# A change to a kernel

A Trainium2 kernel in raw Bass. Each change is traced through the code before it is run; then its result is given, and at the end why.

## The inputs

From the reference program:

~~~python
D_MODEL = 1024
BATCH = 1
SEQ = 1024
DEPTH = 1
DEC_BATCH = 8
DEC_SEQ = 16
PAST_LEN = 512
CHUNK = 64
N_MEM = 256
FOX_HEAD_DIM = 64
FOX_HEADS = D_MODEL // 128
FOX_WIDTH = FOX_HEADS * FOX_HEAD_DIM
POOL_WINDOWS = (2, 4, 8, 16)
POOL_GROUPS = 4
POOL_WIDTH = D_MODEL // 2
POOL_GROUP_DIM = POOL_WIDTH // POOL_GROUPS
POOL_HIST = 15
MEM_HEADS = 4
MEM_WIDTH = D_MODEL // 2
MEM_HEAD_DIM = MEM_WIDTH // MEM_HEADS
N_BRANCH = 3
D_FF = 4 * D_MODEL
Q_BLOCK = 128
EPS = 1e-6
FORGET_BIAS = 2.0
SPLIT_SIZES = (FOX_WIDTH, FOX_WIDTH, FOX_WIDTH, FOX_HEADS, POOL_WIDTH, MEM_WIDTH, N_BRANCH * D_MODEL)
IN_DIM = 3 * FOX_WIDTH + FOX_HEADS + POOL_WIDTH + MEM_WIDTH + N_BRANCH * D_MODEL
kernel_name = 'fox_pool_memory_hybrid_stream_step'
_drawn_inputs = setup_inputs
def setup_inputs(seed: int = 0) -> dict:
    key = jax.random.key(seed)
    ks = jax.random.split(key, 24)
    def nrm(k, shape, scale=1.0):
        return scale * jax.random.normal(k, shape, jnp.float32)
    D = D_MODEL
    return {
        'x_prompt': nrm(ks[0], (BATCH, SEQ, D)),
        'x_sample': nrm(ks[1], (DEC_BATCH, DEC_SEQ, D)),
        'mem_prompt': nrm(ks[2], (BATCH, N_MEM, D)),
        'cache_fox_k': nrm(ks[3], (DEPTH, DEC_BATCH, PAST_LEN, FOX_HEADS, FOX_HEAD_DIM)),
        'cache_fox_v': nrm(ks[4], (DEPTH, DEC_BATCH, PAST_LEN, FOX_HEADS, FOX_HEAD_DIM)),
        'cache_fox_logf': jax.nn.log_sigmoid(FORGET_BIAS + nrm(ks[5], (DEPTH, DEC_BATCH, PAST_LEN, FOX_HEADS), 0.5)),
        'cache_pool': nrm(ks[6], (DEPTH, DEC_BATCH, POOL_HIST, POOL_WIDTH)),
        'cache_mem_k': nrm(ks[7], (DEPTH, DEC_BATCH, N_MEM, MEM_HEADS, MEM_HEAD_DIM)),
        'cache_mem_v': nrm(ks[8], (DEPTH, DEC_BATCH, N_MEM, MEM_HEADS, MEM_HEAD_DIM)),
        'g_attn': 1.0 + nrm(ks[9], (DEPTH, D), 0.1),
        'w_in': nrm(ks[10], (DEPTH, D, IN_DIM), D ** -0.5),
        'b_f': FORGET_BIAS + nrm(ks[11], (DEPTH, FOX_HEADS), 0.1),
        'w_pool': nrm(ks[12], (DEPTH, POOL_GROUPS, POOL_GROUP_DIM, POOL_GROUP_DIM), POOL_GROUP_DIM ** -0.5),
        's_pool': 1.0 + nrm(ks[13], (DEPTH, POOL_WIDTH), 0.1),
        'g_mem': 1.0 + nrm(ks[14], (DEPTH, D), 0.1),
        'w_mkv': nrm(ks[15], (DEPTH, D, 2 * MEM_WIDTH), D ** -0.5),
        'w_br_fox': nrm(ks[16], (DEPTH, FOX_WIDTH, D), FOX_WIDTH ** -0.5),
        'w_br_pool': nrm(ks[17], (DEPTH, POOL_WIDTH, D), POOL_WIDTH ** -0.5),
        'w_br_mem': nrm(ks[18], (DEPTH, MEM_WIDTH, D), MEM_WIDTH ** -0.5),
        'w_out': nrm(ks[19], (DEPTH, D, D), D ** -0.5),
        'g_mlp': 1.0 + nrm(ks[20], (DEPTH, D), 0.1),
        'w_up': nrm(ks[21], (DEPTH, D, D_FF), D ** -0.5),
        'w_down': nrm(ks[22], (DEPTH, D_FF, D), D_FF ** -0.5),
        'g_final': 1.0 + nrm(ks[23], (D,), 0.1),
    }
def setup_inputs(seed=0):
    import zlib
    import numpy as np
    out = dict(_drawn_inputs(seed))
    spreads = {}
    factors = {}
    for name, (base, spread) in spreads.items():
        noise = np.random.default_rng([zlib.crc32(name.encode()), seed]).standard_normal(out[name].shape)
        drawn = base * np.exp(spread * noise) if base else spread * noise
        out[name] = __import__('jax').numpy.asarray(drawn.astype(out[name].dtype))
    for name, factor in factors.items():
        out[name] = (out[name] * factor).astype(out[name].dtype)
    return out
~~~

## The kernel

This version passes the check below. Parts that the changes do not touch are left out, as marked.

~~~python
from contextlib import ExitStack
from dataclasses import dataclass
import concourse.bass as bass
from concourse import mybir
ALU = mybir.AluOpType
ACT = mybir.ActivationFunctionType
F32 = mybir.dt.float32
F32R = mybir.dt.float32r
AX_X = mybir.AxisListType.X
P = 128
BIG = 2.0 ** 127
EPS = 1e-6
# ... lines 13 to 23 left out
def encoder_program(nc, x_prompt, x_sample, mem_prompt, cache_fox_k, cache_fox_v, cache_fox_logf, cache_pool,
# ... lines 25 to 29 left out
    SEQ = x_prompt.shape[1]
    NB, NQ = x_sample.shape[0], x_sample.shape[1]
    PAST = cache_fox_k.shape[2]
    FH, FD = cache_fox_k.shape[3], cache_fox_k.shape[4]
# ... lines 34 to 39 left out
    KT = D // P
    BT = FW // P
    QT = SEQ // P
    NT = QT + 1
    T = NT * P
    TB = T // 3
    MT = NMEM // P
    ST = PAST // P
# ... lines 48 to 79 left out
    def add(kind, i, j=0, src=None, kt=KT, blocks=3, halves=None, hi=0, c=-1):
        last = plan[-1] if plan else None
# ... lines 82 to 177 left out
    with ExitStack() as ctx:
        def sem(name):
            return ctx.enter_context(nc.semaphore(name))
        ps = ctx.enter_context(nc.psum_tensor("ps", [P, 8, 512], F32))
        BASE = (nc.sbuf_base + 31) // 32 * 32
        SIZE = 229120
        ctx.enter_context(nc.sbuf_tensor("map", [P, SIZE // 4], F32))
        def tensor(name, shape, at, dt=F32):
            size = 4
            for n in shape[1:]:
                size *= n
            assert at % 32 == 0 and at + size <= SIZE, (name, at, size)
            return nc.alloc_sbuf_tensor_at(name, shape, dt, offset=BASE + at)
# ... lines 191 to 195 left out
        A_AT, X_AT, W_AT = 0, 8 * KT * T, 8 * KT * T + 8 * BT * T
        C_AT = W_AT + 6 * 4 * KT * P
        A = parts("act", [P, KT, T], A_AT)
        X = parts("branch", [P, BT, T], X_AT)
        x_raw = tensor("branch_raw", [P, BT, T], X_AT + 4 * BT * T)
        w_raw = [tensor(f"w_raw{k}", [P, KT, P], W_AT + 4096 * k) for k in range(2)]
        W = [parts(f"w{k}", [P, KT, P], W_AT + 8192 + 8192 * k) for k in range(2)]
# ... lines 203 to 209 stand in the diff
        g_col = tensor("g_col", [P, KT], C_AT + 1728)
        cnt_col = tensor("cnt_col", [P, 16], C_AT + 1760)
# ... lines 212 to 218 stand in the diff
        x_in = [tensor(f"x_in{k}", [P, D], R_AT + 4096 * k) for k in range(4)]
        xs = [tensor(f"xs{k}", [P, D], R_AT + 16384 + 4096 * k) for k in range(3)]
        x_sq = tensor("x_sq", [P, D], R_AT + 28672)
        g_x = tensor("g_x", [P, D], R_AT + 32768)
        g_m = tensor("g_m", [P, D], R_AT + 36864)
        ME = [tensor(f"memn_{x}", [P, KT, NMEM], X_AT + 4 * T * (2 + BT * n), F32R) for n, x in enumerate(("hi", "lo"))]
        f_x, f_e, f_nl = [tensor(f"f_{n}", [FH, T], R2_AT + 4608 * k) for k, n in enumerate(("x", "e", "nl"))]
        f_zero = tensor("f_zero", [NB * FH, SEQ], R2_AT + 13824)
        f_c = tensor("f_c", [FH, SEQ], R2_AT + 17920)
        f_cs = tensor("f_cs", [NB * FH, PAST + NQ], R2_AT + 22016)
# ... lines 229 to 235 stand in the diff
        UL = P // NB * 2
        UW = 16 + SEQ + NB * UL
        u_t = [tensor(f"u{k}", [P, UW], R_AT + 5184 * k if k else R3_AT + 5120) for k in range(3)]
        pooled = tensor("pooled", [P, T], R_AT + 15552)
# ... lines 240 to 244 left out
        fp = [tensor(f"fox_p{k}", [P, SEQ], R_AT + (4096 * k if k < 2 else 77312)) for k in range(3)]
        fpt = parts("fox_pt", [P, QT, 2 * P], R_AT + 8192)
        negc = tensor("fox_negc", [P, 2, SEQ], R_AT + 24576)
        fo = tensor("fox_o", [P, SEQ], R_AT + 32768)
        gate0 = tensor("gate0", [P, T], R_AT + 36864)
        prod0 = [tensor(f"prod0{k}", [P, TB], R_AT + 41472 + 1536 * k) for k in range(2)]
# ... lines 251 to 256 stand in the diff
        tok_q = [tensor(f"tok_q{k}", [P, 3, P], R3_AT + 1920 + 1536 * k) for k in range(2)]
        kst = [tensor(f"kst{k}", [P, NMEM], R2_AT + 32768 + 1024 * k) for k in range(2)]
        QS = parts("qs", [P, BT, P], R3_AT + 5120)
        KS = parts("ks", [P, BT, P], R3_AT + 9216)
        sf = dict(kraw=tensor("foxs_kraw", [P, ST, 512], R_AT), kt=parts("foxs_kt", [P, 4, ST * P + NQ], R_AT + 8192),
# ... lines 262 to 268 stand in the diff
        mv_raw = tensor("mem_v_raw", [P, MT, 512], R_AT + 4096)
        mk = parts("mem_k", [P, MH, NMEM], R_AT + 8192)
        mv = parts("mem_v", [P, MT, 512], R_AT + 16384)
        mq_raw = [tensor(f"mem_q_raw{k}", [P, SEQ], R_AT + 24576 + 4096 * k) for k in range(2)]
        mq = [parts(f"mem_q{k}", [P, SEQ], R_AT + 32768 + 8192 * k) for k in range(2)]
        mp = [tensor(f"mem_p{k}", [P, NMEM], R_AT + (49152 + 1024 * k if k < 2 else 71680)) for k in range(3)]
        mpt = parts("mem_pt", [P, MT, 2 * P], R_AT + 51200)
        mo = [tensor(f"mem_o{k}", [P, SEQ], R_AT + 55296 + 4096 * k) for k in range(2)]
        mqs_raw = tensor("mqs_raw", [P, BT, P], R_AT + 63488)
        MQS = parts("mqs", [P, BT, P], R_AT + 65536)
# ... lines 279 to 285 stand in the diff
        gate2 = tensor("gate2", [P, T], R_AT + 4 * 7 * T)
        prod1 = [tensor(f"prod1{k}", [P, TB], R3_AT + 6144 + 1536 * k) for k in range(2)]
        prev = [tensor(f"prev{k}", [P, TB], R3_AT + 9216 + 1536 * k) for k in range(3)]
        M = parts("merge", [P, KT, T], R_AT)
        H = tensor("h", [P, KT, T], X_AT)
        E_AT = R_AT + 8 * KT * T
        xtok = [tensor(f"xtok{k}", [P, NT, P], E_AT + 4608 * k) for k in range(2)]
        acc = tensor("h_acc", [P, T], E_AT + 9216)
        sq = [tensor(f"h_sq{k}", [P, TB], E_AT + 13824 + 1536 * k) for k in range(2)]
        ones = tensor("ones", [P, P], E_AT + 16896)
# ... lines 296 to 322 left out
        tok_stored = [sem(f"tok_stored{k}") for k in range(NTOK)]
        kst_stored = sem("kst_stored")
        at_s = group("at", "s_over", "s_read", "negmax", "exp", "recip", "p_ready", "t_over", "pt_hi", "pt_lo",
# ... lines 326 to 332 stand in the diff
        me = group("mem", "in", "hi", "lo", "q_in0", "q_in1", "q_hi", "q_lo")
        xr = group("refill", "in", "hi", "lo")
        ou = group("out", "xtok_in0", "xtok_in1", "turned", "x", "hg_hi", "hg_lo", "sq", "acc", "summed",
                   "rooted", "rstd")
        ff = group("ffn", "a", "hi", "lo")
# ... lines 338 to 346 left out
        def cols(j):
            return slice(j * TB, (j + 1) * TB)
# ... lines 349 to 375 left out
        def split_hi(act, c):
# ... lines 377 to 382 left out
            nc.scalar.activation(W[c % 2][0][:, 0:kt, :], w_raw[c % 2][:, 0:kt, :], ACT.Copy).then_inc(w_hi[c % 2], 1)
        def split_lo(dve, c):
# ... lines 385 to 388 left out
            nc.vector.tensor_tensor(W[c % 2][1][:, 0:kt, :], w_raw[c % 2][:, 0:kt, :],
                                    W[c % 2][0][:, 0:kt, :].bitcast(F32), ALU.subtract).then_inc(w_lo[c % 2], 1)
        UNITS, PAIRS = 16 * BT, 8 * BT
# ... lines 392 to 397 stand in the diff
            return u[:, 16 + SEQ:UW].rearrange("p (b t) -> p b t", b=NB)
        def mix_bank(n):
            return ps[:, (0, 1, 4)[n % 3], 0:TB]
        def norm_tile(t):
            if t < NT:
                return A, slice(t * P, (t + 1) * P), g_x, (xp_rows[:, t, :] if t < QT else xs_rows)
            return ME, slice((t - NT) * P, (t - NT + 1) * P), g_m, mem_rows[:, t - NT, :]
# ... lines 405 to 424 left out
        samples = [Samples(sf, True, ST, FH, QS, 0, heads_flat(cache_fox_k), heads_flat(cache_fox_v)),
                   Samples(sm, False, MT, MH, MQS, NB, heads_flat(cache_mem_k), heads_flat(cache_mem_v))]
        M_SCALE = MD ** -0.5
        block = ctx.enter_context(nc.Block())
        @block.sync
        def _(sp):
# ... lines 431 to 573 left out
            def load_xtok(n):
# ... lines 575 to 578 left out
                cs = slice(n * P, (n + 1) * P)
# ... lines 580 to 589 left out
            for s in plan[FIRST:]:
                for x in range(s.halves):
# ... lines 592 to 614 left out
                    if s.kind in ("memturn", "kturn", "vturn") or s.kind == "qm" and x % 2:
# ... lines 616 to 619 left out
                        cs = slice(s.i * P, (s.i + 1) * P)
                        if s.kind == "memturn":
                            cs = slice(s.i // 2 * P, (s.i // 2 + 1) * P)
                            sp.dma_start((mv_out if s.i % 2 else mk_out)[:, :, cs], buf[:, 0:MT, :]).then_inc(stored, 16)
                        elif s.kind == "qm":
                            sp.dma_start(mem_q[:, s.i, cols(j)], buf[:].rearrange("p t c -> p (t c)")).then_inc(stored, 16)
                        else:
                            big, rest = (kp_out, ks_out) if s.kind == "kturn" else (vp_out, vs_out)
                            tiles = min(3, QT - 3 * j)
                            sp.dma_start(big[:, 3 * j:3 * j + tiles, cs], buf[:, 0:tiles, :]).then_inc(stored, 16)
                            if j == 2:
                                sp.dma_start(rest[:, cs], buf[:, 2, :]).then_inc(stored, 16)
                    if s.kind == "br" and s.i < 2:
# ... lines 633 to 638 left out
                        sp.dma_start(merged[s.i, s.j, :, cols(x)], src[:]).then_inc(prod_stored[i % 2], 16)
# ... lines 640 to 650 left out
            for t in range(NT):
                sp.wait_ge(fin["y"], t + 1)
                dst = yp_rows[:, t, :] if t < QT else y_sample.rearrange("b q d -> (b q) d")
                sp.dma_start(dst, y_t[t % 3][:]).then_inc(y_stored[t % 3], 16)
# ... lines 655 to 661 left out
        def _(pool):
            step = [0]
            def then_next(ins):
                step[0] += 1
                ins.then_inc(consts_step, 1)
                pool.wait_ge(consts_step, step[0])
            nc.gpsimd.memset(eps_t[:], EPS)
            then_next(nc.gpsimd.memset(ident[:], 0.0))
            nc.gpsimd.affine_select(out=ident[:], in_=ident[:], compare_op=ALU.not_equal, fill=1.0, base=0,
# ... lines 671 to 701 stand in the diff
                    pool.wait_ge(sa["s_over"], i)
                for x in range(2):
                    last = nc.gpsimd.tensor_copy(sf["kt"][x][:, :, ST * P:ST * P + NQ],
# ... lines 705 to 712 stand in the diff
            def early(s, half):
                k = s.c % 2
                if half == 0:
# ... lines 716 to 774 left out
            def fox(p, s):
# ... lines 776 to 792 left out
                def values(u):
# ... lines 794 to 798 left out
                    for x in range(blocks):
                        lo = P if x == blocks - 1 else 0
# ... lines 801 to 835 left out
            def sample(k, s):
                a, (i, part) = samples[k], divmod(s, 3)
                c, b = a.base + i, a.b
                def scores():
# ... lines 840 to 842 left out
                    if a.new:
                        pe.wait_ge(sa["k_new"], c + 1)
# ... lines 845 to 849 left out
                    if i >= 2:
                        pe.wait_ge(sa["o_done"], c - 1)
                    elif i:
                        pass
                    elif a.new:
                        pe.wait_ge(at_s["pt_lo"], UNITS)
                    else:
                        pe.wait_ge(at_s["pt_lo"], UNITS + M_UNITS)
# ... lines 858 to 865 left out
                    last.then_inc(sa["s_over"], 1)
                def values():
                    pe.wait_ge(sa["pt_lo"], c)
                    pe.wait_ge(sa["v_lo"], c)
# ... lines 870 to 877 left out
                    last.then_inc(sa["pv_over"], 1)
                def turned_out():
                    pe.wait_ge(sa["om"], c)
# ... lines 881 to 888 stand in the diff
                    if i:
                        pe.wait_ge(sa["om"], c)
                    elif a.new:
                        pe.wait_ge(at_s["o_done"], PAIRS)
                    else:
                        pe.wait_ge(at_s["o_done"], PAIRS + M_PAIRS)
# ... lines 895 to 914 left out
            def mem(s):
                def scores(u):
# ... lines 917 to 919 left out
                    if u == 0:
                        pe.wait_ge(me["lo"], 3)
                    if u >= 2:
                        pe.wait_ge(at_s["exp"], UNITS + u - 1)
# ... lines 924 to 926 left out
                    last.then_inc(at_s["s_over"], 1)
                def values(u):
                    h, j = u // QT, u // 2
                    pe.wait_ge(at_s["pt_lo"], UNITS + u + 1)
                    if j:
                        pe.wait_ge(at_s["o_done"], PAIRS + j)
                    else:
                        pe.wait_ge(sa["om"], NB)
# ... lines 935 to 939 left out
                    last.then_inc(at_s["pv_over"], 1)
                def turn(u):
                    pe.wait_ge(at_s["p_ready"], UNITS + u + 1)
                    pe.wait_ge(at_s["pt_lo"], UNITS + u)
# ... lines 944 to 952 left out
            def x_turn(n):
                pe.wait_ge(ou[f"xtok_in{n % 2}"], 32 * (n // 2 + 1))
                if n:
                    pe.wait_ge(ou["x"], n)
                for t in range(NT):
# ... lines 958 to 963 stand in the diff
                    last = nc.tensor.matmul(ps[:, j, 0:TB], ones[:], acc[:, cols(j)], start=True, stop=True)
                last.then_inc(ou["summed"], 1)
# ... lines 966 to 996 left out
            def last_product(s):
                if s.i == 0 and s.j % 2 == 0:
                    pe.wait_ge(lw["lo"], s.j // 2 + 1)
                if s.j == 0:
                    pe.wait_ge(ff["lo"], 3 * CH * (NCH - 1) + 3 * (CH - 1) + s.i + 1)
# ... lines 1002 to 1023 left out
            def turned(s, x):
                b = s.b + x
                emptied(pe, b - 3)
                dst = bank(b)
                if s.kind == "memturn":
                    emptied(pe, at["memkv", s.i, 0].b)
                    for t in range(MT):
                        last = nc.tensor.transpose(dst[:, t * P:(t + 1) * P], kst[s.i % 2][:, t * P:(t + 1) * P], ident[:])
                elif s.kind == "vturn":
                    emptied(pe, at["v", s.i, 0].b + x)
                    for t in range(3):
                        last = nc.tensor.transpose(dst[:, t * P:(t + 1) * P], vf[:, (3 * x + t) * P:(3 * x + t + 1) * P],
                                                   ident[:])
# ... lines 1037 to 1050 stand in the diff
                    for what in beside.get((s.kind, s.i, s.j, x), ()):
                        beside_pe(*what)
                    j = x * s.blocks // s.halves
# ... lines 1054 to 1057 left out
                    elif s.kind == "br":
                        if s.j == 0 and s.i == 0:
                            pe.wait_ge(po["mix_lo"], 3 * BT)
                        elif s.j == 0:
                            pe.wait_ge(xr["lo"], BT if s.i == 1 else 2 * BT + 1)
                            if s.i == 1:
                                pe.wait_ge(sa["o_done"], NB)
                        product(s, x, X, kt=BT)
                    elif s.kind == "out":
                        if s.i == 0:
                            pe.wait_ge(mg["lo"], 3 * (KT - 1) + j + 1)
# ... lines 1069 to 1075 left out
                    elif s.kind == "down":
                        if s.j == 0:
                            pe.wait_ge(ff["lo"], 3 * CH * s.i + 3 * (CH - 1) + j + 1)
# ... lines 1079 to 1084 left out
        def _(act):
# ... lines 1086 to 1091 left out
            def turned_hi(t):
                act.wait_ge(xn["turned"], t + 1)
                dst, tokens, _, _ = norm_tile(t)
                nc.scalar.activation(dst[0][:, :, tokens], norm_banks(t), ACT.Copy).then_inc(xn["hi"], 1)
# ... lines 1096 to 1171 left out
            def fox(p, s):
# ... lines 1173 to 1179 left out
                if s >= 4 and s % 2 == 0:
                    h = (s - 3) // QT
                    r, other = slice(FD * h, FD * (h + 1)), slice(FD * (1 - h), FD * (2 - h))
                    act.wait_ge(at_s["pv_over"], (u - 3) // 2 + 1)
                    nc.scalar.activation(fot[r, :], ps[other, 4, 0:2 * P], ACT.Copy).then_inc(at_s["o_low"], 1)
# ... lines 1185 to 1188 left out
            def mem_parts():
                act.wait_ge(sa["ot_over"], NB)
                act.wait_ge(sa["v_lo"], NB)
                act.wait_ge(me["in"], 48)
                nc.scalar.activation(mk[0][:], mk_raw[:], ACT.Copy).then_inc(me["hi"], 1)
                queries_hi(0)
                nc.scalar.activation(mv[0][:], mv_raw[:], ACT.Copy).then_inc(me["hi"], 1)
                nc.scalar.activation(MQS[0][:], mqs_raw[:], ACT.Copy).then_inc(me["hi"], 1)
            def queries_hi(h):
                act.wait_ge(me[f"q_in{h % 2}"], 16 * (h // 2 + 1))
                if h >= 2:
                    act.wait_ge(at_s["s_over"], UNITS + QT * (h - 1))
                nc.scalar.activation(mq[h % 2][0][:], mq_raw[h % 2][:], ACT.Copy).then_inc(me["q_hi"], 1)
# ... lines 1202 to 1213 left out
            def keys_hi(a, i, part):
                c = a.base + i
                if i == 0 and part == 0:
                    act.wait_ge(at_s["pv_over"], PAIRS if a.new else PAIRS + M_PAIRS)
                elif part == 0:
                    act.wait_ge(sa["s_over"], c)
                for j in (2 * part, 2 * part + 1):
                    act.wait_ge(sa["kt_over"], 4 * c + j + 1)
                    nc.scalar.activation(a.b["kt"][0][:, j, 0:a.tiles * P], ps[:, j % 2, 0:a.tiles * P],
                                         ACT.Copy).then_inc(sa["kt_hi"], 1)
            def sample(k, s):
                a, (i, part) = samples[k], divmod(s, 3)
                c, b = a.base + i, a.b
# ... lines 1227 to 1238 stand in the diff
                        nc.scalar.activation(p, p, ACT.Exp, bias=col(MX, c), scale=-1.0,
                                             accum_out=col(SUM, c)).then_inc(sa["exp"], 1)
                    else:
# ... lines 1242 to 1247 left out
                    nc.scalar.activation(p, p, ACT.Copy, scale=col(RC, c)).then_inc(sa["p_ready"], 1)
                elif part == 0:
                    out()
                elif part == 1:
# ... lines 1252 to 1262 left out
                    if i:
                        act.wait_ge(sa["pv_over"], c)
# ... lines 1265 to 1268 left out
                    last.then_inc(sa["v_hi"], 1)
                elif i + 1 < NB:
                    keys_hi(a, i + 1, 1)
            def refill(k, g):
                if g == 0:
                    act.wait_ge(xr["in"], 16 * BT * (k + 1))
                nc.scalar.activation(X[0][:, g, 0:SEQ], x_raw[:, g, 0:SEQ], ACT.Copy).then_inc(xr["hi"], 1)
                if k and g == BT - 1:
                    act.wait_ge(sa["o_done"], 2 * NB)
                    nc.scalar.activation(X[0][:, :, SEQ:T], sm["os"][:], ACT.Copy).then_inc(xr["hi"], 1)
# ... lines 1279 to 1318 left out
            def leave(s, j):
# ... lines 1320 to 1377 left out
                elif s.kind in ("q", "k"):
                    dst, rest, scale = (fq, QS, FD ** -0.5) if s.kind == "q" else (fk, KS, 1.0)
# ... lines 1380 to 1392 left out
                elif s.kind == "vturn":
                    w = min(3, QT - 3 * j)
                    nc.scalar.activation(fv[:, 3 * j:3 * j + w, 0:4:3, :],
                                         src[:, 0:w * P].rearrange("p (t h c) -> p t h c", c=FD, h=2),
                                         ACT.Copy).then_inc(ev_hi, 1)
                elif s.kind == "gate":
# ... lines 1399 to 1401 left out
                    if s.i == 2 and s.j == 1:
                        act.wait_ge(sa["pt_lo"], 2 * NB)
                        act.wait_ge(sa["s_over"], 2 * NB)
# ... lines 1405 to 1415 left out
            for s in plan[FIRST:]:
                per = s.halves // s.blocks
                for x in range(s.halves):
# ... lines 1419 to 1422 left out
                    if s.kind == "out" and x == 0:
# ... lines 1424 to 1427 left out
                        nc.scalar.activation(H[:, s.i, :].rearrange("p (j t) -> p j t", j=3), ps[:, 0:3, 0:TB],
                                             ACT.Copy).then_inc(ou["x"], 1)
# ... lines 1430 to 1432 left out
                fin_stats(t)
        @block.vector
# ... lines 1435 to 1441 stand in the diff
                dve.wait_ge(xn["recip"], t + 1)
                if t >= 3:
# ... lines 1444 to 1448 left out
                nc.vector.scalar_tensor_tensor(out=xs[t % 3][:], in0=x_in[t % 4][:], scalar=col(NM, t),
                                               in1=norm_tile(t)[2][:], op0=ALU.mult,
                                               op1=ALU.mult).then_inc(xn["scaled"], 1)
            def turned_lo(t):
                dst, tokens, _, _ = norm_tile(t)
                dve.wait_ge(xn["hi"], t + 1)
                nc.vector.tensor_tensor(dst[1][:, :, tokens], norm_banks(t), dst[0][:, :, tokens].bitcast(F32),
                                        ALU.subtract).then_inc(xn["done"], 1)
# ... lines 1457 to 1468 left out
            last.then_inc(po["clear"], 1)
            split_lo(dve, 2)
# ... lines 1471 to 1477 stand in the diff
            nc.vector.tensor_scalar(mask_new[:], mask_new[:], -1.0, BIG, ALU.add, ALU.mult)
            def forget(what):
                if what == "neg":
                    emptied(dve, plan[4].b)
                    nc.vector.scalar_tensor_tensor(out=f_e[:], in0=f_x[:], scalar=-1.0, in1=f_x[:], op0=ALU.mult,
                                                   op1=ALU.min).then_inc(fs["log"], 1)
                if what == "plus":
                    dve.wait_ge(fs["log"], LOG["exp"])
                    nc.vector.tensor_scalar(f_e[:], f_e[:], 1.0, None, ALU.add).then_inc(fs["log"], 1)
                if what == "logf":
                    dve.wait_ge(fs["log"], LOG["ln"])
                    nc.vector.scalar_tensor_tensor(out=f_x[:], in0=f_x[:], scalar=0.0, in1=f_e[:], op0=ALU.min,
                                                   op1=ALU.subtract).then_inc(fs["log"], 1)
                    dve.wait_ge(fs["log"], LOG["logf"])
                    nc.vector.tensor_scalar(f_nl[:], f_x[:], -1.0, None, ALU.mult).then_inc(fs["log"], 1)
                if what == "scan":
                    dve.wait_ge(fs["log"], LOG["neg_logf"])
                    dve.wait_ge(fs["zero"], 1)
                    nc.vector.tensor_tensor_scan(f_c[:], f_nl[:, 0:SEQ], f_zero[0:FH, :], 0.0, ALU.add,
                                                 ALU.add).then_inc(fs["c"], 1)
                if what == "tok":
# ... lines 1499 to 1501 left out
                    nc.vector.tensor_scalar(f_ext[:, 0:PAST], ps[0:NB * FH, 1, 0:PAST], -1.0, None,
                                            ALU.mult).then_inc(fs["ext"], 1)
                if what == "cs":
                    dve.wait_ge(fs["ext"], 1)
                    dve.wait_ge(fs["new_in"], 16 * NB)
                    nc.vector.tensor_tensor_scan(f_cs[:], f_ext[:], f_zero[:, 0:PAST + NQ], 0.0, ALU.add,
                                                 ALU.add).then_inc(fs["cs"], 1)
            steps = [0]
            def pool_means(g):
                if g == 0:
                    dve.wait_ge(po["w_hi"], 1)
                    nc.vector.tensor_tensor(wp[1][:], wp_raw[:], wp[0][:].bitcast(F32), ALU.subtract).then_inc(po["w_lo"], 1)
# ... lines 1514 to 1522 left out
                for x in range(g + 1):
                    dst, d = u_t[1 + x % 2], 2 ** x
# ... lines 1525 to 1555 left out
            def turned_parts(u, dst, blocks):
                cs = slice(u % 2 * P, (u % 2 + 1) * P)
# ... lines 1558 to 1590 left out
                    nc.vector.tensor_tensor(dst[1][:], src[:], dst[0][:].bitcast(F32), ALU.subtract).then_inc(me["lo"], 1)
# ... lines 1592 to 1597 left out
            def mem(s):
# ... lines 1599 to 1608 left out
                if s >= 4 and s % 2 == 0:
                    h, i = divmod(s - 3, QT)
                    j = (s - 3) // 2
                    dve.wait_ge(at_s["pv_over"], PAIRS + j + 1)
                    if h >= 2 and i == 1:
                        dve.wait_ge(at_s["o_stored"], 16 * (BT + h - 1))
                    nc.vector.tensor_copy(mo[h % 2][:, (i - 1) * P:(i + 1) * P],
                                          ps[:, 4, 0:2 * P]).then_inc(at_s["o_done"], 1)
                if s % QT == 2 and s // QT + 1 < MH:
                    queries_lo(s // QT + 1)
            def keys_lo(a, i, part):
                c = a.base + i
                for j in (2 * part, 2 * part + 1):
                    dve.wait_ge(sa["kt_hi"], 4 * c + j + 1)
                    nc.vector.tensor_tensor(a.b["kt"][1][:, j, 0:a.tiles * P], ps[:, j % 2, 0:a.tiles * P],
                                            a.b["kt"][0][:, j, 0:a.tiles * P].bitcast(F32),
                                            ALU.subtract).then_inc(sa["kt_lo"], 1)
            def queries(a, i):
                c, per = a.base + i, a.heads // 4
                if i:
                    dve.wait_ge(sa["s_over"], c)
                for x in range(2):
                    w = P + NQ * per
                    for h in range(per):
                        r = slice(P // per * h, P // per * (h + 1))
                        dst = a.b["qpad"][x][r, :].rearrange("p (j w) -> p j w", w=w)[:, :, h * NQ:(h + 1) * NQ]
                        last = nc.vector.tensor_copy(dst, a.q[x][r, :, i * NQ:(i + 1) * NQ].bitcast(F32))
                last.then_inc(sa["q_pad"], 1)
            def first(k, part):
                a = samples[k]
                if part == 0:
                    dve.wait_ge(at_s["pv_over"], PAIRS + M_PAIRS * k)
# ... lines 1641 to 1651 left out
                    dve.wait_ge(sa["q_clear"], k + 1)
                    queries(a, 0)
            def sample(k, s):
# ... lines 1655 to 1672 stand in the diff
                    nc.vector.tensor_tensor(new, new, mask_new[:], ALU.add).then_inc(sa["masked"], 1)
                    dve.wait_ge(sa["masked"], c + 1)
                    dve.wait_ge(sa["s_over"], c + 1)
# ... lines 1676 to 1683 left out
                elif part == 0 and i < NB:
                    dve.wait_ge(sa["s_over"], c + 1)
                    nc.vector.tensor_reduce(col(MX, c), ps[:, 2, 0:a.tiles * P], AX_X, ALU.max).then_inc(sa["max"], 1)
                    dve.wait_ge(sa["max"], M_UNITS + i + 1)
                    nc.vector.tensor_scalar(col(NM, c), col(MX, c), -M_SCALE, None, ALU.mult).then_inc(sa["negmax"], 1)
# ... lines 1689 to 1709 left out
                elif part == 2:
                    if i + 1 < NB:
                        keys_lo(a, i + 1, 1)
                    dve.wait_ge(sa["v_hi"], c + 1)
# ... lines 1714 to 1717 left out
                    last.then_inc(sa["v_lo"], 1)
# ... lines 1719 to 1725 left out
                    nc.vector.tensor_tensor(X[1][:, :, SEQ:T], sm["os"][:], X[0][:, :, SEQ:T].bitcast(F32),
                                            ALU.subtract).then_inc(xr["lo"], 1)
            def rstd_recip():
                for j in range(3):
                    dve.wait_ge(ou["rooted"], j + 1)
                    nc.vector.reciprocal(rstd[:, cols(j)], rstd[:, cols(j)]).then_inc(ou["rstd"], 1)
            def last_lo(q):
                dve.wait_ge(lw["hi"], q + 1)
                nc.vector.tensor_tensor(LW[1][:, :, last_piece(q)], last_raw[:, :, last_piece(q)],
                                        LW[0][:, :, last_piece(q)].bitcast(F32), ALU.subtract).then_inc(lw["lo"], 1)
            def fin_out(t):
# ... lines 1737 to 1743 left out
                nc.vector.scalar_tensor_tensor(out=y_t[t % 3][:], scalar=col(NM, t), in1=g_y[:],
                                               in0=fin_banks(t).rearrange("p b c -> p (b c)"), op0=ALU.mult,
                                               op1=ALU.mult).then_inc(fin["y"], 1)
# ... lines 1747 to 1771 left out
            def leave(s, j):
                b, width = s.b + j, min(TB, SEQ - j * TB)
                src = bank(b)[:, 0:TB]
                free = bank_free[b % 3]
                if s.kind in ("q", "k"):
# ... lines 1777 to 1782 stand in the diff
                            last = nc.vector.scalar_tensor_tensor(out=low[y, h, j * TB:j * TB + width], in0=src[r, 0:width],
                                                                  scalar=scale, op0=ALU.mult, op1=ALU.subtract,
                                                                  in1=high[r, h, j * TB:j * TB + width].bitcast(F32))
                    if j == 2:
                        last = nc.vector.scalar_tensor_tensor(out=rest[1][:, s.i, :], in0=src[:, LAST:TB], scalar=scale,
                                                              in1=rest[0][:, s.i, :].bitcast(F32), op0=ALU.mult,
                                                              op1=ALU.subtract)
                    last.then_inc(free, 1)
                elif s.kind == "v":
# ... lines 1792 to 1797 left out
                    nc.vector.tensor_copy(vf[:, cols(j)], src).then_inc(free, 1)
                elif s.kind == "vturn":
# ... lines 1800 to 1804 left out
                    nc.vector.tensor_tensor(fv[:, 3 * j:3 * j + w, 1:3, :],
                                            src[:, 0:w * P].rearrange("p (t h c) -> p t h c", c=FD, h=2),
                                            fv[:, 3 * j:3 * j + w, 0:4:3, :].bitcast(F32), ALU.subtract).then_inc(free, 1)
                elif s.kind == "br":
# ... lines 1809 to 1816 left out
                    gate, dst = (gate1, prod1[i % 2]) if s.i else (gate0, prod0[i % 2])
                    gate = gate2 if s.i == 2 and s.j == 1 else gate
                    finished(dve, b)
                    nc.vector.scalar_tensor_tensor(out=dst[:], in0=gate[:, cols(j)], scalar=1.0, in1=src, op0=ALU.add,
                                                   op1=ALU.mult).then_inc(free, 1)
# ... lines 1822 to 1825 left out
                    nc.vector.tensor_tensor(dst[:], dst[:], prev[i % 3][:], ALU.add).then_inc(mg["added"], 1)
# ... lines 1827 to 1894 left out
~~~

## The check

Each version is built for the chip and then run in the instruction-level simulator with its race detector on. The run must end, and the outputs must be finite and agree with the reference within bounds. A version can fail by a data race, a semaphore race, a deadlock, NaN or inf, wrong values, a read of memory that it has not written, or a refusal by the build. The simulator fills memory that was never written with NaN and refuses most reads of bytes that still belong to an earlier tile.

## Change 1, to the kernel above

~~~diff
--- before.py
+++ after.py
@@ -203,7 +203,6 @@
         ident = tensor("ident", [P, P], C_AT)
         ident_r = tensor("ident_r", [P, P], C_AT + 512, F32R)
         causal_r = tensor("causal_r", [P, P], C_AT + 1024, F32R)
-        rsel = tensor("rsel", [P, NQ], C_AT + 1536)
         mask_new = tensor("mask_new", [P, NQ], C_AT + 1600)
         eps_t = tensor("eps_t", [P, 1], C_AT + 1664)
         s_col = tensor("s_col", [P, BT], C_AT + 1696)
@@ -212,7 +211,6 @@
         small = tensor("small", [P, 20], C_AT + 1824)
         MX, NM, SUM, RC = [[small[:, 4 * i + k:4 * i + k + 1] for k in range(4)] for i in range(4)]
         PAD = small[:, 16:17]
-        ident_2 = tensor("ident_2", [P, FD], C_AT + 1920, F32R)
         R_AT = C_AT + 2176
         R2_AT = R_AT + 44544
         R3_AT = R_AT + 76800
@@ -229,7 +227,6 @@
         f_ext = tensor("f_ext", [NB * FH, PAST + NQ], R2_AT + 24128)
         f_cache = tensor("f_cache", [P, ST, NB * FH], R2_AT + 26240)
         f_tok = tensor("f_tok", [P, NT, FH], R2_AT + 27264)
-        f_m3 = tensor("f_m3", [P, NB, NQ], R2_AT + 27552)
         f_m4 = tensor("f_m4", [P, NB, NQ], R2_AT + 28064)
         f_cm = tensor("f_cm", [P, P], R2_AT + 28576)
         f_b = tensor("f_b", [FH, 1], R2_AT + 29088)
@@ -251,6 +248,7 @@
         fq = parts("fox_q", [P, 2, SEQ], R2_AT)
         fk = tensor("fox_k", [P, 2, SEQ], R2_AT + 16384, F32R)
         fv = tensor("fox_v", [P, QT, 4, FD], R2_AT + 24576, F32R)
+        kf = tensor("fox_kf", [P, T], R_AT + 8192)
         vf = tensor("fox_vf", [P, T], R2_AT + 32768)
         fot = tensor("fox_ot", [P, 2 * P], R3_AT + 13824)
         tok = [tensor(f"tok{k}", [P, 3, P], R_AT + 36864 + 1536 * k) for k in range(NTOK)]
@@ -262,7 +260,7 @@
                   qpad=parts("foxs_qpad", [P, 4 * (P + 2 * NQ)], R_AT + 25088),
                   bias=tensor("foxs_bias", [P, PAST + NQ], R_AT + 30208), om=tensor("foxs_om", [P, 512], R_AT + 32768),
                   pt=parts("foxs_pt", [P, ST + 1, P], R_AT + 36864),
-                  p=tensor("foxs_p", [P, PAST + NQ], R_AT + 41984), block=tensor("foxs_block", [P, 512], R_AT + 44096),
+                  p=tensor("foxs_p", [P, PAST + NQ], R_AT + 41984),
                   vnraw=tensor("foxs_vnraw", [NQ, 512], R_AT + 46144), v=parts("foxs_v", [P, ST, 512], R_AT + 48256),
                   vraw=tensor("foxs_vraw", [P, ST, 512], R_AT + 64640), vn=parts("foxs_vn", [P, 512], R_AT + 72832))
         mk_raw = tensor("mem_k_raw", [P, MH, NMEM], R_AT)
@@ -279,7 +277,7 @@
         sm = dict(kraw=tensor("mems_kraw", [P, MT, 512], R_AT), vraw=tensor("mems_vraw", [P, MT, 512], R_AT + 4096),
                   kt=parts("mems_kt", [P, 4, MT * P], R_AT + 8192), v=parts("mems_v", [P, MT, 512], R_AT + 16384),
                   p=tensor("mems_p", [P, MT * P], R_AT + 24576), pt=parts("mems_pt", [P, MT, P], R_AT + 25600),
-                  om=tensor("mems_om", [P, 512], R_AT + 27648), block=tensor("mems_block", [P, 512], R_AT + 29696),
+                  om=tensor("mems_om", [P, 512], R_AT + 27648),
                   os=tensor("mems_os", [P, 4, P], R_AT + 69632),
                   qpad=parts("mems_qpad", [P, 4 * (P + NQ)], R_AT + 31744))
         gate1 = tensor("gate1", [P, T], R3_AT + 1536)
@@ -326,7 +324,7 @@
                      "pv_over", "o_low", "o_done", "negc_in", "o_stored")
         sa = group("sample", "k_in", "v_in", "vn_in", "bias_in", "q_clear", "q_pad", "kt_over", "kt_hi", "kt_lo",
                    "s_over", "masked", "s_read", "negmax", "exp", "recip", "p_ready", "pt_over", "pt_hi", "pt_lo",
-                   "v_hi", "v_lo", "pv_over", "om", "ot_over", "o_hi", "o_done", "block", "max", "k_new")
+                   "v_hi", "v_lo", "pv_over", "om", "ot_over", "o_hi", "o_done", "ones", "max", "k_new")
         mg = group("merge", "added", "hi", "lo")
         prod_stored = [sem(f"prod_stored{k}") for k in range(2)]
         prev_in = [sem(f"prev_in{k}") for k in range(3)]
@@ -392,6 +390,11 @@
         M_UNITS, M_PAIRS = MH * QT, MH * QT // 2
         def col(group_of, u):
             return group_of[u % 4]
+        def turned_rows():
+            return ps[:, 2, :].rearrange("p (j w) -> p j w", w=P)
+        def own_block(h):
+            r = slice(FD * h, FD * (h + 1))
+            return r, turned_rows()[r, :, h * NQ:(h + 1) * NQ]
         def turned_tiles():
             return ps[:, 2:4, :].rearrange("p a (x q) -> p (a x) q", q=P)
         def pooled_view(u):
@@ -671,31 +674,16 @@
                                     pattern=[[-1, P]], channel_multiplier=1).then_inc(consts_made, 1)
             for t in range(16):
                 nc.gpsimd.memset(cnt_col[:, t:t + 1], 1.0 / (t + 1))
-            nc.gpsimd.memset(f_m3[:], 1.0)
             nc.gpsimd.memset(f_m4[:], 1.0)
             then_next(nc.gpsimd.memset(f_cm[:], 0.0))
             nc.gpsimd.affine_select(out=f_cm[:], in_=f_cm[:], compare_op=ALU.is_ge, fill=-BIG, base=0,
                                     pattern=[[-1, P]], channel_multiplier=1)
-            nc.gpsimd.affine_select(out=f_m3[:], in_=f_m3[:], compare_op=ALU.is_equal, fill=0.0, base=0,
-                                    pattern=[[-NQ, NB], [-1, NQ]], channel_multiplier=1)
             then_next(nc.gpsimd.affine_select(out=f_m4[:], in_=f_m4[:], compare_op=ALU.is_ge, fill=0.0,
                                               base=0, pattern=[[-NQ, NB], [-1, NQ]], channel_multiplier=1))
             nc.gpsimd.affine_select(out=f_m4[:], in_=f_m4[:], compare_op=ALU.is_ge, fill=0.0, base=NQ - 1,
                                     pattern=[[NQ, NB], [0, NQ]], channel_multiplier=-1).then_inc(fs["masks"], 1)
-            def head_blocks(a):
-                mine = a.b["block"]
-                then_next(nc.gpsimd.memset(mine[:], 1.0))
-                view = mine[:].rearrange("p (h d) -> p h d", h=a.heads)
-                then_next(nc.gpsimd.affine_select(out=view, in_=view, compare_op=ALU.is_ge, fill=0.0, base=0,
-                                                  pattern=[[-NQ, a.heads], [0, 512 // a.heads]],
-                                                  channel_multiplier=1))
-                nc.gpsimd.affine_select(out=view, in_=view, compare_op=ALU.is_ge, fill=0.0, base=NQ - 1,
-                                        pattern=[[NQ, a.heads], [0, 512 // a.heads]],
-                                        channel_multiplier=-1).then_inc(sa["block"], 1)
-            pool.wait_ge(at_s["s_over"], UNITS)
             for k in range(2):
                 pool.wait_ge(prod_stored[k], 16 * 3 * KT // 2)
-            head_blocks(samples[0])
             pool.wait_ge(at_s["o_stored"], 16 * BT)
             for i in range(NB):
                 if i:
@@ -705,8 +693,7 @@
                                                  KS[x][:, :, i * NQ:(i + 1) * NQ].bitcast(F32))
                 last.then_inc(sa["k_new"], 1)
             pool.wait_ge(me["q_lo"], MH)
-            nc.gpsimd.memset(ones[:], 1.0)
-            head_blocks(samples[1])
+            nc.gpsimd.memset(ones[:], 1.0).then_inc(sa["ones"], 1)
         @block.tensor
         def _(pe):
             EARLY = {5: (0,), 6: (1,), 7: (2,), 8: (3, 4, 5), 9: (6, 7), 10: (8, 9, 10, 11)}
@@ -881,8 +868,8 @@
                     if i < NB:
                         pe.wait_ge(sa["s_read" if a.new else "exp"], c + 1)
                     for j in range(4):
-                        last = nc.tensor.matmul(ps[:, 2, j * NQ:(j + 1) * NQ], b["om"][:, j * P:(j + 1) * P],
-                                                rsel[:], start=True, stop=True)
+                        lo = j * (P - NQ * a.heads // 4)
+                        last = nc.tensor.transpose(ps[:, 2, lo:lo + P], b["om"][:, j * P:(j + 1) * P], ident[:])
                     last.then_inc(sa["ot_over"], 1)
                 def turn():
                     pe.wait_ge(sa["p_ready"], c + 1)
@@ -958,6 +945,7 @@
                     last = nc.tensor.transpose(ps[:, t // 3, t % 3 * P:(t % 3 + 1) * P], xtok[n % 2][:, t, :], ident[:])
                 last.then_inc(ou["turned"], 1)
             def rstd_sums():
+                pe.wait_ge(sa["ones"], 1)
                 pe.wait_ge(ou["acc"], 3 * (KT - 1))
                 pe.wait_ge(ou["x"], KT)
                 for j in range(3):
@@ -1037,14 +1025,8 @@
                 else:
                     emptied(pe, at["k", s.i, 0].b + x)
                     for t in range(3):
-                        tile = 3 * x + t
-                        for n in range(2):
-                            if tile < QT:
-                                last = nc.tensor.matmul(dst[:, t * P + n * FD:t * P + (n + 1) * FD],
-                                                        fk[:, n, tile * P:(tile + 1) * P], ident_2[:], start=True, stop=True)
-                            else:
-                                last = nc.tensor.matmul(dst[:, t * P:(t + 1) * P], KS[n][:, s.i, :], ident_r[:],
-                                                        start=(n == 0), stop=(n == 1))
+                        last = nc.tensor.transpose(dst[:, t * P:(t + 1) * P], kf[:, (3 * x + t) * P:(3 * x + t + 1) * P],
+                                                   ident[:])
                 last.then_inc(blk_over, 1)
             for s in plan[FIRST:]:
                 for x in range(s.halves):
@@ -1227,12 +1209,14 @@
                 p = b["p"][:, 0:a.width()]
                 def out():
                     act.wait_ge(sa["ot_over"], c)
-                    src = ps[:, 2, 0:4 * NQ].rearrange("p (j q) -> p j q", q=NQ)
                     if a.new:
-                        nc.scalar.activation(X[0][:, :, SEQ + (i - 1) * NQ:SEQ + i * NQ], src,
-                                             ACT.Copy).then_inc(sa["o_hi"], 1)
+                        for h in range(2):
+                            r, src = own_block(h)
+                            last = nc.scalar.activation(X[0][r, :, SEQ + (i - 1) * NQ:SEQ + i * NQ], src, ACT.Copy)
+                        last.then_inc(sa["o_hi"], 1)
                     else:
-                        nc.scalar.activation(b["os"][:, :, (i - 1) * NQ:i * NQ], src, ACT.Copy).then_inc(sa["o_done"], 1)
+                        nc.scalar.activation(b["os"][:, :, (i - 1) * NQ:i * NQ], turned_rows()[:, :, 0:NQ],
+                                             ACT.Copy).then_inc(sa["o_done"], 1)
                 if part == 0 and i < NB:
                     if a.new:
                         act.wait_ge(sa["s_read"], c + 1)
@@ -1435,7 +1419,6 @@
         def _(dve):
             dve.wait_ge(consts_made, 1)
             nc.vector.tensor_copy(ident_r[:], ident[:])
-            nc.vector.tensor_tensor(ident_2[:], ident[:, 0:FD], ident[:, FD:P], ALU.add)
             def scaled(t):
                 dve.wait_ge(xn["rooted"], t + 1)
                 nc.vector.reciprocal(col(NM, t), col(RC, t)).then_inc(xn["recip"], 1)
@@ -1471,7 +1454,6 @@
             nc.vector.memset(f_zero[:], 0.0).then_inc(fs["zero"], 1)
             dve.wait_ge(fs["masks"], 1)
             nc.vector.tensor_copy(causal_r[:], f_cm[:])
-            nc.vector.tensor_reduce(rsel[:], f_m3[:].rearrange("p h q -> p q h"), AX_X, ALU.add)
             nc.vector.tensor_reduce(mask_new[:], f_m4[:].rearrange("p h q -> p q h"), AX_X,
                                     ALU.add).then_inc(fs["mask_sum"], 1)
             dve.wait_ge(fs["mask_sum"], 1)
@@ -1655,18 +1637,18 @@
                 a, (i, part) = samples[k], divmod(s, 3)
                 c, b = a.base + i, a.b
                 def masked_out():
-                    if i == 1:
-                        dve.wait_ge(sa["block"], k + 1)
                     dve.wait_ge(sa["pv_over"], c)
                     if c >= 2:
                         dve.wait_ge(sa["ot_over"], c - 1)
-                    nc.vector.tensor_tensor(b["om"][:], ps[:, 4, :], b["block"][:], ALU.mult).then_inc(sa["om"], 1)
+                    nc.vector.tensor_copy(b["om"][:], ps[:, 4, :]).then_inc(sa["om"], 1)
                 def out():
                     if a.new:
                         dve.wait_ge(sa["o_hi"], c)
                         cs = slice(SEQ + (i - 1) * NQ, SEQ + i * NQ)
-                        nc.vector.tensor_tensor(X[1][:, :, cs], ps[:, 2, 0:4 * NQ].rearrange("p (j q) -> p j q", q=NQ),
-                                                X[0][:, :, cs].bitcast(F32), ALU.subtract).then_inc(sa["o_done"], 1)
+                        for h in range(2):
+                            r, src = own_block(h)
+                            last = nc.vector.tensor_tensor(X[1][r, :, cs], src, X[0][r, :, cs].bitcast(F32), ALU.subtract)
+                        last.then_inc(sa["o_done"], 1)
                 if part == 0 and i < NB and a.new:
                     dve.wait_ge(sa["bias_in"], 16 * (c + 1))
                     new = b["bias"][:, a.tiles * P:a.width()]
@@ -1777,6 +1759,8 @@
                     dst, rest, scale = (fq, QS, FD ** -0.5) if s.kind == "q" else (fk, KS, 1.0)
                     dve.wait_ge(ev_hi, s.e + j + 1)
                     high, low = dst if s.kind == "q" else (dst, dst)
+                    if s.kind == "k":
+                        nc.vector.tensor_copy(kf[:, cols(j)], src)
                     for h in range(2):
                         r, other = slice(FD * h, FD * (h + 1)), slice(FD * (1 - h), FD * (2 - h))
                         for y in ((r, other) if s.kind == "q" else (other,)):
~~~

### Trace

1. The hunks in order.
- `rsel`, `ident_2`, `f_m3` and both `block` tensors go. No address moves.
- `kf` [P, T] arrives at R_AT + 8192, 4 * 1152 = 4608 bytes, so R_AT + 8192..12800.
- Semaphore `block` becomes `ones`.
- Helpers `turned_rows` and `own_block` are views of PSUM bank 2.
- Pool: the `f_m3` work, `head_blocks` and `wait_ge(at_s["s_over"], UNITS)` go. The memset of `ones` increments `sa["ones"]`.
- PE: `turned_out` uses four 128-wide transposes in bank 2. `rstd_sums` waits on `ones`. `kturn` transposes `kf`.
- ACT and DVE: `out` reads bank 2 by head halves. DVE: `om` is a plain copy, `ident_2` and `rsel` are no longer made, and the k `leave` writes `kf`.

2. `turned_out` for fox: heads = 8, so `lo = j * (128 - 32) = 96j`, and the writes are 0..127, 96..223, 192..319, 288..415. Do later transposes destroy wanted columns? The row of `om` for head 2j + h, query q is 32j + 16h + q: `queries` places it at j*160 + 16h, which is offset 32j + 16h within window j*128. After the transpose it lands at 96j + 32j + 16h = 128j + 16h. Wanted ranges are 0..31, 128..159, 256..287 and 384..415. j=1 starts at 96, past 31; j=2 starts at 192, past 159; j=3 starts at 288, past 287. Nothing wanted is lost.

3. Partitions after the transpose are the 128 columns of block j: 0..63 belong to head 2j, 64..127 to head 2j + 1. `own_block(h)` takes partitions 64h..64h+63 and columns 16h..16h+15 of each 128. This is exactly the diagonal that the mask and `rsel` sum produced. The shape is [64, 4, 16], matching `X[0][r, :, SEQ + (i-1)*NQ : SEQ + i*NQ]`.

4. Memory samples: heads = 4, `lo = 112j`, wanted rows 16j, landing at 128j. Writes end at 336 + 128 = 464, inside 512. The reader takes `turned_rows()[:, :, 0:NQ]`, [P, 4, 16], all 128 partitions of head j. Rows 64..127 of `om` are no longer masked; could they poison an identity product? `queries` fills none of those query columns and a `q_clear` semaphore guards the padding, so their scores are zero and the softmax uniform. The values are finite, and the reader takes none of the columns they land in.

5. Bank 2 is now used to column 416 or 464 instead of 64. PSUM safety is by bank × quadrant, as the Trainium skill's PSUM page says. Before writing, PE waits `s_read` or `exp` at c + 1, so this sample's score readers are finished. The next scores wait `o_done >= c - 1` for i >= 2: at c = 2 that is 1, the output of sample 0. For i = 1 no output has been turned in that group yet. Does `turn` touch bank 2? Its waits on `om` and `at_s["o_done"]` are the waits of bank 4. Its destination lines are left out, but a write into bank 2 there would already have met the old output read in the same bank and quadrants.

6. Output counts: ACT issues two copies and the last increments `o_hi` once, on a FIFO engine. DVE waits `o_hi >= c`, subtracts twice and increments `o_done` once. Each subtract has one PSUM input and one SBUF input, on the same partitions as the output. The totals are unchanged: NB for fox, 2*NB after memory.

7. `masked_out` drops the wait on `block`. What else did that wait cover? Fox `om` at R_AT + 32768 lies on `fo`, which a DMA stores. DVE waits `pv_over >= c`. PE reached it after `k_new >= 1`, and Pool reaches `k_new` only after `at_s["o_stored"] >= 16 * BT` and both `prod_stored` waits. The store is therefore ordered. Memory `om` at R_AT + 27648 lies on `mq_raw`. Its readers are ACT, through `q_hi`, and DVE's own `queries_lo`, whose `q_lo` increment PE waits for before the products behind the `pv_over` that DVE waits for. This closes without the removed semaphore.

8. Pool loses the `s_over` wait. Its next writes are the `kt` tails within R_AT + 8192..25088, over `fpt` and the head of `negc`. They stand behind `o_stored >= 64`. The fourth fox store follows `o_done`, that follows `pv_over`, and that follows every score read and every `fpt` read. The removed wait was implied.

9. `ones` lies at R_AT + 73728 + 16896 = R_AT + 90624, on `fot`. Its memset still follows `me["q_lo"] >= MH`, long after fox. The old path to PE ran through `block`, DVE and `om`; the new one is `pe.wait_ge(sa["ones"], 1)`, met by a single increment.

10. Pool constants: the `f_m4` memset, then the `f_cm` memset with `then_next`, then the selects. Each select still follows a wait, and `fs["masks"]` is still raised by the final one. `mask_sum` is still on the `mask_new` reduce. Every printed use of the deleted names is gone.

11. `kturn` contents: DVE copies `src` [P, 384] into `kf[:, cols(j)]` before the final `free` increment. PE waits `emptied(pe, at["k", s.i, 0].b + x)` and reads tiles 3x..3x+2, columns 384x..384x+383, the same block. At x = 2, tile 8 is columns 1024..1151, the sample tokens sent to `ks_out`. Scale is 1.0 for k, so raw values are right. Input, identity and output are all fp32.

12. `kf` against other owners of R_AT + 8192..12800:
- `x_in[2..3]` belong to the norm phase.
- `u_t[1]` (5184..10368) and `u_t[2]` (10368..15552) belong to the pool means. Are those finished before pair 0's k? `u_t[0]` at R3_AT + 5120 shares bytes with `QS`, which q's third block of pair 0 writes. The means start from `u_t[0]`, so the last means stand before that block on DVE, and k leaves later.
- `fpt` high (8192..16384) is the serious one.

13. Could ACT fill `fpt` for pair p before `kturn` p has read `kf`? The write needs `t_over` from a PE turn, and PE completes in order, so the question is the place of fox step 1 or 2 in `beside`, which is left out. Existing evidence: `vf` at R2_AT + 32768 = R_AT + 77312 is the same address as `fp[2]`. `vturn` reads therefore already had to precede unit 2, which suggests that fox starts after the turning stages.

14. Could k of pair p + 1 overwrite `fpt` while `values` still reads? The last output step is s = 18 and PE order decides. `fq` and `fk` are single buffers, so scores end before q and k leave, but the three-step tail is not bound by them. `plan` and `beside` are left out. No printed line shows the tail beyond the next k product.

15. Weighing: the arithmetic of the overlapping transposes, the counts and the removed waits all close. The riskiest new access is DVE's write to `kf` over `fpt`. It is ordered through the k product's completion if the fox tail precedes it on PE, and the reader side is closed by `emptied(pe, at["k", s.i, 0].b + x)`. The forecast is a pass, with a data race on those bytes as the remaining risk.

Verdict before the run: it passes the check (chance of passing: 77 in 100).

### Result

The version passed the check. It also gave the right result on a Trainium2 chip.

## Why change 1 passed

A near version failed with a data race:

~~~text
RaceCondition: Single-core race (core 0)
READ(ones_199) without proper synchronization with prior op WRITE(ones_199) which is Pool instruction #46, but this READ is only synchronized with Pool instructions through #45.
Prior Instruction I-1227 :  PL Memset wait:S[mem_q_lo]>=4 out=[dt.float32@ones_199_set:[[128, 128], [1, 128]]] mode=Const constant=1065353216 
Current Instruction I-9473 :  PE Matmult wait:S[out_x]>=8 out=[dt.float32@ps_set:[[4096, 128], [1, 384]]] in=[dt.float32@h_acc_196_set:[[1152, 128], [1, 384]], dt.float32@ones_199_set:[[128, 128], [1, 128]]] start_tensor_calc=True stop_tensor_calc=True tile_size=(128, 128) tile_position=(0, 0) 
~~~

From that version to this one:

~~~diff
--- before.py
+++ after.py
@@ -325,5 +325,5 @@
         sa = group("sample", "k_in", "v_in", "vn_in", "bias_in", "q_clear", "q_pad", "kt_over", "kt_hi", "kt_lo",
                    "s_over", "masked", "s_read", "negmax", "exp", "recip", "p_ready", "pt_over", "pt_hi", "pt_lo",
-                   "v_hi", "v_lo", "pv_over", "om", "ot_over", "o_hi", "o_done", "max", "k_new")
+                   "v_hi", "v_lo", "pv_over", "om", "ot_over", "o_hi", "o_done", "ones", "max", "k_new")
         mg = group("merge", "added", "hi", "lo")
         prod_stored = [sem(f"prod_stored{k}") for k in range(2)]
@@ -694,5 +694,5 @@
                 last.then_inc(sa["k_new"], 1)
             pool.wait_ge(me["q_lo"], MH)
-            nc.gpsimd.memset(ones[:], 1.0)
+            nc.gpsimd.memset(ones[:], 1.0).then_inc(sa["ones"], 1)
         @block.tensor
         def _(pe):
@@ -946,4 +946,5 @@
                 last.then_inc(ou["turned"], 1)
             def rstd_sums():
+                pe.wait_ge(sa["ones"], 1)
                 pe.wait_ge(ou["acc"], 3 * (KT - 1))
                 pe.wait_ge(ou["x"], KT)
~~~

`ones` is memset by Pool and read by PE in `rstd_sums`. In the old kernel `head_blocks(samples[1])` followed that memset. Its `sa["block"]` increment reached DVE through `dve.wait_ge(sa["block"], k + 1)`, and PE through `sa["om"]`. The change removes the head masks and with them that whole path, although `ones` has nothing to do with masking. The new `.then_inc(sa["ones"], 1)` on the memset and `pe.wait_ge(sa["ones"], 1)` before the matmuls replace it.

The near version lacks exactly those lines. Its message pairs Pool Memset I-1227 (`mem_q_lo`>=4) with PE Matmult I-9473 (`out_x`>=8). The read is ordered only through Pool instruction #45, while the memset is #46. Instruction #45 is likely the last copy that raises `k_new`. `ou["acc"]` and `ou["x"]` show that other engines progressed, not that Pool's memset finished.

The rule comes from the message: the reader's waits must reach the writer's own completion. The PSUM page agrees that an increment attached to the producing instruction fires on completion.

The output rewrite holds by arithmetic. Transposes at `lo` = 96j leave columns 128j to 128j+31 intact (112j and 128j+15 for memory), and `own_block` takes the diagonal.

The trace in hindsight. The forecast was right. Step 9 decided it: it traced the old path "through `block`, DVE and `om`" and named the new wait with its single increment. Steps 2 to 4 carry the values; recounted, 416 and 464 columns, R_AT + 90624 and R_AT + 77312 all hold. Step 12 guesses the place of the pool means, step 13 argues from the old `vf` and `fp[2]` overlap, and step 14 stays open on left-out `plan` and `beside`. The clean simulator run settles those orders for the checker. Step 15 ranks `kf` over `fpt` as riskiest, yet its quoted `emptied` line closes only the `kf` write-to-read side; the near version broke at `ones`.

To carry over. When a removed block of Pool work carried a semaphore, list every earlier Pool write that its increment also ordered, including buffers unrelated to the block. Check that each reader on another engine still has a wait reaching that write's completion.
